# A change to a kernel

A Trainium2 kernel in Tile. Each change is traced through the code before it is run; then its result is given, and at the end why.

## The inputs

From the reference program:

~~~python
D_MODEL = 1024
BATCH = 1
SEQ = 256
DEPTH = 2
MEM_LEN = 256
RMS_EPS = 1e-6
ROPE_THETA = 500000.0
ROPE_FRACTION = 4
Q_BLOCK = 128
MOBA_HEADS = 6
MOBA_DIM = 64
MOBA_BLOCK = 256
MOBA_TOPK = 3
MOBA_Q_BLOCK = 64
DIFF_HEADS = 4
DIFF_QK_DIM = 32
DIFF_V_DIM = 64
SB_HEADS = 6
SB_DIM = 64
XATTN_HEADS = 4
XATTN_DIM = 128
MOBA_W = MOBA_HEADS * MOBA_DIM
DIFF_QK_W = DIFF_HEADS * 2 * DIFF_QK_DIM
DIFF_W = DIFF_HEADS * DIFF_V_DIM
SB_W = SB_HEADS * SB_DIM
D_MIX = MOBA_W + DIFF_W + SB_W
IN_SPLIT_SIZES = (MOBA_W, MOBA_W, MOBA_W, MOBA_W,
                  DIFF_QK_W, DIFF_QK_W, DIFF_W, DIFF_W,
                  SB_W, SB_W, SB_W, SB_W)
D_IN = 4 * MOBA_W + 2 * DIFF_QK_W + 2 * DIFF_W + 4 * SB_W
XATTN_W = XATTN_HEADS * XATTN_DIM
CHUNK = 64
N_META = 16
META_PAD = CHUNK - N_META
HEAD_DIM = 64
A_HEADS = 8
IDX_HEADS = 8
IDX_DIM = 64
DSA_MAX_K = 256
A_QBLK = 64
B_HEADS = 8
B_VDIM = 2 * HEAD_DIM
C_HEADS = 8
C_KV_HEADS = 2
C_WINDOW = 128
D_WIDTH = 512
D_FF = 2816
def setup_inputs(seed=0):
    out = dict(first_inputs(seed))
    for name, value in second_inputs(seed + 1).items():
        if name != "x":
            out[name + "_2"] = value
    return out
def setup_inputs(seed=0):
    import zlib
    import numpy as np
    out = dict(_drawn_inputs(seed))
    spreads = {}
    factors = {'diff_lambda_q1': 5.412,
     'diff_head_norm_g': 3.951,
     'xattn_norm_g': 7.955,
     'mem_norm_g': 5.571,
     'ev_a_q_norm_2': 8.0,
     'ev_a_k_norm_2': 8.0,
     'od_c_q_norm_2': 8.0,
     'od_c_k_norm_2': 8.0,
     'od_c_sinks_2': 8.0,
     'od_d_scale_2': 3.012}
    for name, (base, spread) in spreads.items():
        noise = np.random.default_rng([zlib.crc32(name.encode()), seed]).standard_normal(out[name].shape)
        drawn = base * np.exp(spread * noise) if base else spread * noise
        out[name] = __import__('jax').numpy.asarray(drawn.astype(out[name].dtype))
    for name, factor in factors.items():
        out[name] = (out[name] * factor).astype(out[name].dtype)
    return out
~~~

## The kernel

This version passes the check below. Parts that the changes do not touch are left out, as marked.

~~~python
import math
from contextlib import ExitStack
import numpy as np
import concourse.bass as bass
import concourse.tile as tile
from concourse import mybir
from concourse._compat import with_exitstack
F32 = mybir.dt.float32
F32R = mybir.dt.float32r
BF16 = mybir.dt.bfloat16
I32 = mybir.dt.int32
AF = mybir.ActivationFunctionType
OP = mybir.AluOpType
AX = mybir.AxisListType
PSUM = bass.MemoryType.PSUM
P = 128
# ... lines 17 to 19 left out
T1 = 256
META = 16
# ... lines 22 to 27 left out
INV64 = [1.0, 0.193922758102417, 0.03760603070259094, 0.00729266507551074,
         0.001414213445968926, 0.00027424818836152554, 5.3182957344688475e-05,
         1.0313385246263351e-05]
INV32 = [1.0, 0.03760603070259094, 0.001414213445968926, 5.3182957344688475e-05]
# ... lines 32 to 43 left out
TWO_PI = 6.28125, 0.0019350051879882812, 3.019916050561733e-07
TURN = 12582912.0
G_ATTN, G_XATTN, G_MEM, G_FINAL, G_FFN1, G_MIX, G_FFN2, G_DSCALE, G_HEADS = (
    0, 16, 32, 48, 56, 72, 88, 104, 108)
G_ROWS = 114
def shape_constants():
    cols, at, n, part = [], {}, 0, []
    def put(name, a):
        nonlocal n
        a = np.asarray(a, np.float32)
        full = np.zeros((P, a.shape[1]), np.float32)
        full[: a.shape[0]] = a
        at[name] = (n, a.shape[1])
        cols.append(full)
        n += a.shape[1]
# ... lines 59 to 82 stand in the diff
    part.append(n)
    t = np.arange(T2)
    ang = t[None, :].astype(np.float32) * np.asarray(INVR, np.float32)[p % 32][:, None]
    put("rcos", np.cos(ang.astype(np.float64)))
    put("rsin", np.sin(ang.astype(np.float64)))
    chunk = (t + 48) // 64
    adm, win = [], []
    for q0, nq, nk, _ in SEGS:
        qc, kc = chunk[q0 : q0 + nq, None], chunk[None, :nk]
        adm.append(np.where(kc <= qc, 0.0, NEG))
        win.append(np.where((t[None, :nk] < META) | ((kc <= qc) & (kc >= qc - 2)), 0.0, NEG))
    adm, win = np.concatenate(adm, 1), np.concatenate(win, 1)
    put("adm", adm)
    put("adm2", 2 * adm + NEG)
    put("win", win)
    gam = np.log(1.0 - 2.0 ** (-5.0 - np.arange(8)))
# ... lines 99 to 105 stand in the diff
        self.name, self.kt, self.step, self.tokens, self.ncols = name, kt, step, tokens, ncols
        kk = min(8, 2048 // step)
        self.groups = []
        for g in range(0, ncols, step):
            n = min(step, ncols - g)
            self.groups.append((g, n, [(w, k0, min(kk, kt - k0), c0 + g, n) for k0 in range(0, kt, kk)]))
class Norm:
    def __init__(self, m, t, g0, t0=0):
        self.m, self.t, self.g0, self.t0 = m, t, g0, t0
        self.xs = [None] * KD
        self.acc = self.row = self.col = None
    def add(self, k, h):
# ... lines 118 to 121 left out
    def square(self, h, k):
# ... lines 123 to 125 left out
        if self.acc is None:
# ... lines 127 to 129 left out
        if k == KD - 1:
            m.spawn(self.stats(), 2)
            m.hold = lambda: self.row is not None
    def stats(self):
        m, nc, t = self.m, self.m.nc, self.t
        tk = m.toks(t)
        ps = m.pt()
        for i, t0 in enumerate(tk):
            nc.tensor.matmul(ps[:, i : i + 1], self.acc[:, t0 : t0 + P], m.c("ones")[:, :1], start=True, stop=True)
        self.col = m.mean_rsqrt(ps, len(tk), D, keep=True)
        yield 2
        self.row = m.spread(self.col, t)
class Model:
    def __init__(self, ctx, tc, io, out, probe=None):
        self.tc, self.nc, self.io, self.out = tc, tc.nc, io, out
        self.probe = probe or (lambda name, ap: None)
        pool = lambda name, **k: ctx.enter_context(tc.tile_pool(name=name, bufs=1, **k))
        self.cp, self.wp, self.ap, self.pp = pool("c"), pool("w"), pool("a"), pool("p", space=PSUM)
        self.now, self.tasks, self.lanes, self.evacs, self.lates, self.hold = 0, [], [], [], [], None
        self.plan = self.make_plan()
# ... lines 150 to 155 stand in the diff
    def lane(self, gens, width, stagger):
        self.lanes.append([list(gens), width, stagger, [], -99])
    def late(self, fn):
        self.lates.append(fn)
    @staticmethod
    def step(task, now):
        try:
            task[0] = now + (next(task[1]) or 1)
            return True
        except StopIteration:
            return False
    def tick(self):
        self.now += 1
        lates, self.lates = self.lates, []
        if self.hold is not None:
            self.run_tasks()
        if self.hold is None or self.hold():
# ... lines 173 to 179 left out
        for lane in self.lanes:
            gens, width, stagger, active, last = lane
            lane[3] = active = [t for t in active if t[0] > self.now or self.step(t, self.now)]
            if gens and len(active) < width and self.now >= last + stagger:
                task = [self.now, gens.pop(0)]
                lane[4] = self.now
                if self.step(task, self.now):
                    active.append(task)
# ... lines 188 to 193 left out
    def until(self, cond):
        for _ in range(400):
# ... lines 196 to 199 left out
    def fm(self, t=T2, dt=F32):
        return self.ap.tile([P, t], dt, tag="fm", name="fm", bufs=FM_BUFS)
    def vt(self, n=512):
        return self.ap.tile([P, n], F32, tag="vt", name="vt", bufs=VT_BUFS)
    def wide(self):
        halves = self.vt(), self.vt()
        return lambda c0, n: halves[c0 // 512][:, c0 % 512 : c0 % 512 + n]
    def small(self, n=48, dt=F32):
        return self.ap.tile([P, n], dt, tag="small", name="small", bufs=SMALL_BUFS)
    def kept(self, n=24):
        return self.ap.tile([P, n], F32, tag="kept", name="kept", bufs=8)
    def keep(self, n, name, dt=F32):
        return self.cp.tile([P, n], dt, name=name)
    def ps(self, tag, bufs):
        return self.pp.tile([P, 512], F32, tag=tag, name=tag, bufs=bufs)
    def pm(self):
        return self.ps("pm", 3)
    def pa(self):
        return self.ps("pa", 2)
    def pt(self):
        return self.ps("pt", 2)
    def po(self):
        return self.ps("po", 1)
    def c(self, name, rows=P):
        c0, n = AT[name]
        return self.const[:rows, c0 : c0 + n]
    def gain(self, i):
        return self.gains[:, i : i + 1]
    def make_plan(self):
        io, plan = self.io, []
        def put(*a, **k):
            plan.append(Proj(*a, **k))
        for l in range(DEPTH):
            w, kv = io["w_in"][l], io["w_xkv"]
            put("mqk", w, 0, 768, KD)
            put("mv", w, 768, 384, KD, 384, True)
            put("dv", w, 2048, 256, KD, 256, True)
            put("dqk", w, 1536, 512, KD)
            put("sv", w, 3328, 384, KD, 384, True)
            put("sqk", w, 2560, 768, KD)
            put("mg", w, 1152, 384, KD)
            put("dg", w, 2304, 256, KD)
            put("sg", w, 3712, 384, KD)
            if l == 0:
                put("memk", kv[0], 0, 512, KD)
# ... lines 245 to 261 left out
        for name, c0, n in (("ik", 2048, 72), ("iq", 1536, 512), ("av", 1024, 512), ("aqk", 0, 1024),
                            ("bv", 3144, 1024), ("bqk", 2120, 1024), ("bg", 4168, 1024)):
            put(name, w, c0, n, KD)
        put("ev", io["ev_w_out_2"][0], 0, D, 12)
        ffn(0, 2)
        ffn(1, 1)
        w = io["od_w_in_2"][0]
        for name, c0, n in (("ckv", 512, 256), ("cq", 0, 512), ("dx", 768, 512)):
            put(name, w, c0, n, KD)
        put("od", io["od_w_out_2"][0], 0, D, KD)
        ffn(1, 2)
        return plan
    def load_weights(self, pieces=1):
        w, k0, nk, c0, n = self.chunks[len(self.raws)]
        raw = self.wp.tile([P, 2048], F32, tag="raw", name="raw", bufs=3)[:, : nk * n].rearrange("p (k c) -> p k c", k=nk)
        for k in range(0, nk, nk // pieces):
            part = slice(k, k + nk // pieces)
            self.nc.sync.dma_start(raw[:, part], w[(k0 + k) * P : (k0 + part.stop) * P, c0 : c0 + n].rearrange("(k p) c -> p k c", p=P))
        self.raws.append(raw)
    def feed_weights(self, count):
        nc = self.nc
        for _ in range(count):
            i = len(self.parts)
            if self.parts and self.parts[-1][2] is not None:
# ... lines 286 to 289 left out
            if i == len(self.parts):
                while len(self.raws) <= min(i, len(self.chunks) - 1):
# ... lines 292 to 295 left out
                half = slice(0, nk // 2)
                self.parts.append([hi, lo, nk // 2])
            else:
                hi, lo, at = self.parts[i]
                half = slice(at, nk)
                self.parts[i][2] = None
            raw = self.raws[i][:, half]
            nc.scalar.activation(hi[:, half], raw, AF.Copy)
            low = lambda: nc.vector.tensor_sub(lo[:, half], raw, hi[:, half].bitcast(F32))
            if half.start:
# ... lines 306 to 312 left out
    def use_weights(self):
        i = self.used
        self.until(lambda: len(self.parts) > i and self.parts[i][2] is None and not self.lates or len(self.parts) > i + 1)
        return self.parts[i][:2]
    def split(self, x, t, into, at, scalar=None, now=False):
        nc = self.nc
        hi, lo = self.fm(t, F32R), self.fm(t, F32R)
        if scalar is None:
            nc.scalar.activation(hi, x, AF.Copy)
        else:
            nc.scalar.activation(hi, x, AF.Copy, scale=scalar)
        def low():
            if scalar is None:
                nc.vector.tensor_sub(lo, x, hi.bitcast(F32))
            else:
                nc.vector.scalar_tensor_tensor(lo, x, scalar, hi.bitcast(F32), op0=OP.mult, op1=OP.subtract)
            into[at] = (hi, lo)
        low() if now else self.late(low)
    def project(self, name, xs, evac, t=T2, t0=0):
        nc = self.nc
        job = next(self.plan)
        assert job.name == name, (job.name, name)
        for g, n, chunks in job.groups:
            outs = [(m, min(P, n - m)) for m in range(0, n, P)] if not job.tokens else [(0, P), (P, P)]
            pss = [self.pm() for _ in outs]
            for _, k0, nk, _, _ in chunks:
                hi, lo = self.use_weights()
                for i, ((m, mc), ps) in enumerate(zip(outs, pss)):
                    for half in (range(0, (nk + 1) // 2), range((nk + 1) // 2, nk)):
                        for k in half:
                            self.until(lambda: xs[k0 + k] is not None)
                            xh, xl = xs[k0 + k]
                            for j in range(3):
                                if job.tokens:
                                    a = (xh, xh, xl)[j][:, m : m + P]
                                    b = (hi, lo, hi)[j][:, k]
                                    o = ps[:, :n]
                                else:
# ... lines 351 to 358 stand in the diff
                            if k0 + nk == job.kt:
                                if job.tokens:
                                    self.evacs.append(lambda i=i, ps=ps: evac(i, g, n, ps))
                                else:
                                    self.evacs.append(lambda m=m, mc=mc, ps=ps: evac((g + m) // P, mc, ps))
                        self.tick()
    def newton(self, v, y, a):
        nc = self.nc
        nc.vector.tensor_single_scalar(y.bitcast(I32), v.bitcast(I32), 1, op=OP.logical_shift_right)
        nc.vector.tensor_scalar(y.bitcast(I32), y.bitcast(I32), -1.0, float(0x5F3759DF), op0=OP.mult, op1=OP.add)
        for _ in range(3):
            nc.vector.scalar_tensor_tensor(a, y, -0.5, y, op0=OP.mult, op1=OP.mult)
            nc.vector.tensor_mul(a, a, v)
            nc.vector.scalar_tensor_tensor(y, a, 1.5, y, op0=OP.add, op1=OP.mult)
    def rsqrt(self, v, n, keep=False):
        y = self.kept()[:, :n] if keep else self.small()[:, :n]
        self.newton(v, y, self.small()[:, :n])
# ... lines 376 to 378 left out
    def mean_rsqrt(self, ps, n, dim, keep=False):
        v = self.small()[:, :n]
        self.nc.vector.tensor_scalar(v, ps[:, :n], 1.0 / dim, EPS, op0=OP.mult, op1=OP.add)
        return self.rsqrt(v, n, keep)
    def spread(self, col, t):
        nc = self.nc
        ps = self.pt()
        for i, t0 in enumerate(self.toks(t)):
            nc.tensor.transpose(ps[:, t0 : t0 + P], col[:, i : i + 1].to_broadcast([P, P]), self.c("ident"))
        row = self.fm(t)
        nc.scalar.activation(row, ps[:, :t], AF.Copy)
        return row
    def head_factors(self, tiles, t, per, got):
        nc = self.nc
        sqs = []
        for x in tiles:
            sq = self.fm(t)
            nc.scalar.activation(sq, x, AF.Square)
            sqs.append(sq)
        yield 1
        ps = self.pt()
        n, nh = 32 * len(tiles), 2 * len(tiles)
        for j, sq in enumerate(sqs):
            nc.tensor.matmul(ps[32 * j : 32 * j + 32, :t], self.c("sums" if per == 2 else "ones"), sq, start=True, stop=True)
        x = self.fm(t)
        nc.scalar.activation(x[:n], ps[:n, :t], AF.Copy)
        yield 1
        ps = self.pt()
        tk = self.toks(t)
        for i, t0 in enumerate(tk):
            self.transposed(x[:n, t0 : t0 + P], n, ps[:, i * P : i * P + n])
        v = self.small()[:, : nh * len(tk)]
        nc.vector.tensor_scalar(
            v.rearrange("p (i h) -> p i h", h=nh),
            ps[:, : len(tk) * P].rearrange("p (i h r) -> p i h r", r=16, h=8)[:, :, :nh, 0],
            per / P, EPS, op0=OP.mult, op1=OP.add)
        col = self.rsqrt(v, nh * len(tk))
        yield 2
        ps = self.pt()
        for i, t0 in enumerate(tk):
            self.transposed(col[:, i * nh : (i + 1) * nh], P, ps[:nh, t0 : t0 + P])
        hi, lo = self.fm(t, F32R)[:nh], self.fm(t, F32R)[:nh]
        nc.scalar.activation(hi, ps[:nh, :t], AF.Copy)
        nc.vector.tensor_sub(lo, ps[:nh, :t], hi.bitcast(F32))
        yield 2
        for j in range(len(tiles)):
            ps = self.pt()
            sel = self.headsel[:nh, j * P : (j + 1) * P]
# ... lines 427 to 431 left out
    def exps(self, ps, segs, scale, init=None):
        nc = self.nc
        out, m, s = self.vt(), self.small(4), self.small(4)
        for i, (c0, n, mask) in enumerate(segs):
            o = out[:, c0 : c0 + n]
            nc.vector.tensor_tensor_reduce(
                o, ps[:, c0 : c0 + n], mask, scale=-scale, scalar=3e38 if init is None else init,
                op0=OP.add, op1=OP.min, accum_out=m[:, i : i + 1])
            nc.scalar.activation(o, o, AF.Exp, scale=-1.0, bias=m[:, i : i + 1], accum_out=s[:, i : i + 1])
        return out, m, s
    def over(self, out, segs, s):
        nc = self.nc
        r = self.small(4)
        nc.vector.reciprocal(r[:, : len(segs)], s[:, : len(segs)])
        for i, (c0, n, _) in enumerate(segs):
            o = out[:, c0 : c0 + n]
            nc.vector.tensor_scalar_mul(o, o, r[:, i : i + 1])
    def causal_scores(self, q, k, ps, strict=False):
# ... lines 450 to 454 left out
    def causal_flip(self, p):
        nc = self.nc
        pt = self.pt()
        for i in range(3):
            nc.tensor.transpose(pt[:, i * P : (i + 1) * P], p[:, i * P : (i + 1) * P], self.c("ident"))
        pts = self.vt()
        nc.scalar.activation(pts[:, :384], pt[:, :384], AF.Copy)
        return pts
    def causal_pair(self, pts, v, c0, got):
        nc = self.nc
        po = self.po()
        for i, p in enumerate(pts):
            nc.tensor.matmul(po[64 * i : 64 * i + 64, :T1], v[0][:, c0 + 64 * i : c0 + 64 * i + 64], p[:, :T1], start=True, stop=False)
        for i, p in enumerate(pts):
            nc.tensor.matmul(po[64 * i : 64 * i + 64, P:T1], v[1][:, c0 + 64 * i : c0 + 64 * i + 64], p[:, T1 : T1 + P], start=False, stop=True)
        got(po[:, :T1])
    def causal_segs(self):
        cm = self.c("causal")
        return (0, P, cm[:, P:]), (P, T1, cm)
    def scalar_copy(self, out, x):
        self.nc.scalar.activation(out, x, AF.Copy)
    def transposed(self, src, rows, dst):
        self.nc.tensor.transpose(dst, src, self.c("ident")[:rows, :rows])
    def setup(self):
        nc, io = self.nc, self.io
        self.const = self.keep(CONST.shape[1], "const")
        cut = [0, *PARTS, CONST.shape[1]]
        def constants(i):
            nc.sync.dma_start(self.const[:, cut[i] : cut[i + 1]], io["const"][:, cut[i] : cut[i + 1]])
# ... lines 484 to 491 stand in the diff
                for a in range(2):
# ... lines 493 to 530 stand in the diff
            (nc.vector.tensor_copy if name == "x" else self.scalar_copy)(tile_, ps[:, :T1])
            self.tx[name].append(tile_)
# ... lines 533 to 569 stand in the diff
            norm.add(k, by_features("x", k))
# ... lines 571 to 590 stand in the diff
            self.neglam = self.keep(2, "neglam")
            for i in range(2):
                nc.vector.tensor_mul(prod, lam[:, 2 * i], lam[:, 2 * i + 1])
                nc.vector.tensor_reduce(e[:, 2 * i : 2 * i + 2], prod.rearrange("p (l d) -> p l d", l=2), axis=AX.X, op=OP.add)
            nc.scalar.activation(e, e, AF.Exp)
            yield 1
            nc.vector.tensor_sub(self.neglam, e[:, 2:4], e[:, 0:2])
            for l in range(DEPTH):
                nc.vector.tensor_scalar_add(self.neglam[:, l : l + 1], self.neglam[:, l : l + 1], -self.lam_init(l))
                i = G_HEADS + 4 + l
                nc.vector.tensor_scalar_mul(self.gain(i), self.gain(i), 1.0 - self.lam_init(l))
            self.sinks, self.negsinks = sinks, self.keep(8, "negsinks")
            nc.vector.tensor_scalar_mul(self.negsinks, sinks, -1.0)
# ... lines 604 to 609 stand in the diff
                self.transposed(meta[k // 4][:, (k % 4) * P : (k % 4 + 1) * P], META, ps[:, k * META : (k + 1) * META])
            nc.vector.tensor_copy(self.meta, ps[:, : KD * META].rearrange("p (k t) -> p k t", k=KD))
            self.metahi, self.metalo = (
                self.keep(KD * META, n, F32R).rearrange("p (k t) -> p k t", k=KD) for n in ("metahi", "metalo"))
            sq = self.fm()
            for k in range(KD):
                gain = self.gain(G_FFN1 + k)
                nc.scalar.activation(self.metahi[:, k], self.meta[:, k], AF.Copy, scale=gain)
                nc.vector.scalar_tensor_tensor(self.metalo[:, k], self.meta[:, k], gain, self.metahi[:, k].bitcast(F32),
                                               op0=OP.mult, op1=OP.subtract)
            nc.scalar.activation(sq[:, : KD * META].rearrange("p (k t) -> p k t", k=KD), self.meta, AF.Square)
            self.metasq = self.keep(META, "metasq")
            nc.vector.tensor_reduce(self.metasq, sq[:, : KD * META].rearrange("p (k t) -> p t k", k=KD), axis=AX.X, op=OP.add)
            yield 1
            acc = None
            for k in range(KD):
                x = by_features("mem", k)
                yield 1
                sq = self.fm(T1)
                nc.scalar.activation(sq, x, AF.Square)
                if acc is None:
                    acc = sq
                else:
                    nc.gpsimd.tensor_add(acc, acc, sq)
            yield 3
            ps = self.pt()
            for i in range(2):
                nc.tensor.matmul(ps[:, i : i + 1], acc[:, i * P : (i + 1) * P], self.c("ones")[:, :1], start=True, stop=True)
            col = self.mean_rsqrt(ps, 2, D, keep=True)
# ... lines 639 to 645 stand in the diff
        return 0.8 - 0.6 * math.exp(-0.3 * l)
    def rotate(self, ps, t, perm, cos, sin, into, at):
        nc = self.nc
        x, a, out = (self.fm(t) for _ in range(3))
        hi, lo = self.fm(t, F32R), self.fm(t, F32R)
        nc.scalar.activation(hi, ps[:, :t], AF.Copy)
        nc.scalar.activation(x, ps[:, :t], AF.Copy)
        nc.vector.tensor_sub(lo, ps[:, :t], hi.bitcast(F32))
        nc.gpsimd.tensor_mul(a, x, cos)
        def rest():
            pr = self.pt()
            nc.tensor.matmul(pr[:, :t], self.perms[perm], hi, start=True, stop=False)
            nc.tensor.matmul(pr[:, :t], self.perms[perm], lo, start=False, stop=True)
            nc.vector.tensor_mul(x, pr[:, :t], sin)
            nc.gpsimd.tensor_add(out, a, x)
            into[at] = out
            return
            yield
        self.spawn(rest(), 1)
    def silu(self, ps, t, row, got):
        nc = self.nc
        x, th = self.fm(t), self.fm(t)
        nc.vector.scalar_tensor_tensor(x, ps[:, :t], 0.5, row, op0=OP.mult, op1=OP.mult)
        nc.scalar.activation(th, x, AF.Tanh)
        def rest():
            nc.vector.scalar_tensor_tensor(th, th, 1.0, x, op0=OP.add, op1=OP.mult)
            got(th)
        self.late(rest)
    def hybrid(self, l, hs, norm, after):
        nc = self.nc
        xs = norm.xs
        tables = []
        self.hold = lambda: len(tables) == 2
        def fold():
            while norm.row is None or len(self.rope) < 2:
                yield 1
            for c, s in self.rope:
                cr, sr = self.fm(T1), self.fm(T1)
                nc.gpsimd.tensor_mul(cr, c, norm.row)
                nc.gpsimd.tensor_mul(sr, s, norm.row)
                tables.append((cr, sr))
        self.spawn(fold(), 1)
        def rotated(name, tiles, perm, which):
            self.project(name, xs, lambda m, mc, ps: self.rotate(ps, T1, perm, *tables[which], tiles, m), T1)
        def values(name):
            v = [self.vt(), self.vt()]
            def evac(i, g, n, ps):
                nc.scalar.activation(v[i][:, g : g + n], ps[:, :n], AF.Copy, scale=norm.col[:, i : i + 1])
# ... lines 694 to 697 left out
        def merge(j):
            while gates[j] is None:
# ... lines 700 to 703 left out
        def done(j, po):
            o = self.fm(T1)
            nc.scalar.activation(o, po, AF.Copy)
            outs[j] = o
        def moba(j):
            while mqk[3 + j] is None:
                yield 1
            ps_ = []
            for i in range(2):
                ps, sl = self.pa(), slice(64 * i, 64 * i + 64)
                self.causal_scores(mqk[j][sl], mqk[3 + j][sl], ps)
                ps_.append(self.exps(ps, segs, 0.125))
# ... lines 716 to 718 left out
            for p, _, s in ps_:
                self.over(p, segs, s)
            yield 1
            pts = []
            for p, _, _ in ps_:
                pts.append(self.causal_flip(p))
                yield 1
            yield 1
            self.causal_pair(pts, mv, P * j, lambda po: done(j, po))
            yield 1
            yield from merge(j)
        mqk = [None] * 6
        rotated("mqk", mqk, "perm64", 0)
        mv = values("mv")
# ... lines 733 to 739 stand in the diff
                pr = []
                for c in range(2):
                    ps, sl = self.pa(), slice(64 * i + 32 * c, 64 * i + 32 * c + 32)
                    self.causal_scores(dqk[j][sl], dqk[2 + j][sl], ps)
                    pr.append(self.exps(ps, segs, 32**-0.5))
                    yield 1
                yield 1
                (p0, _, s0), (p1, _, s1) = pr
                r0, r1 = self.small(4), self.small(4)
                nc.vector.reciprocal(r0[:, :2], s0[:, :2])
                nc.vector.reciprocal(r1[:, :2], s1[:, :2])
                nc.vector.tensor_scalar_mul(r1[:, :2], r1[:, :2], self.neglam[:, l : l + 1])
                for n, (c0, nn, _) in enumerate(segs):
                    a, b = p0[:, c0 : c0 + nn], p1[:, c0 : c0 + nn]
                    nc.vector.tensor_scalar_mul(b, b, r1[:, n : n + 1])
                    nc.vector.scalar_tensor_tensor(a, a, r0[:, n : n + 1], b, op0=OP.mult, op1=OP.add)
                yield 1
                pts.append(self.causal_flip(p0))
                yield 1
            yield 1
            self.causal_pair(pts, dv, P * j, lambda po: done(3 + j, po))
            yield 1
            g = self.gain(G_HEADS + 4 + l)
            def got(_, rows):
                nc.vector.scalar_tensor_tensor(outs[3 + j], outs[3 + j], g, rows, op0=OP.mult, op1=OP.mult)
            yield from self.head_factors([outs[3 + j]], T1, 2, got)
            yield from merge(3 + j)
        dv = values("dv")
        dqk = [None] * 4
# ... lines 769 to 775 stand in the diff
                ps, sl = self.pa(), slice(64 * i, 64 * i + 64)
                self.causal_scores(sqk[j][sl], sqk[3 + j][sl], ps, strict=True)
                e = self.vt()
                nc.scalar.activation(e[:, :384], ps[:, :384], AF.Exp, scale=0.125)
                es.append(e)
                yield 1
            for e in es:
                a, beta, inc = self.vt(), self.vt(), self.vt()
                n = 384
                nc.vector.tensor_scalar(a[:, :n], e[:, :n], 1e30, 1.0, op0=OP.min, op1=OP.add)
                nc.vector.reciprocal(a[:, :n], a[:, :n])
                nc.vector.scalar_tensor_tensor(beta[:, :n], e[:, :n], 1e30, a[:, :n], op0=OP.min, op1=OP.mult)
                for c0, n in ((0, P), (P, T1)):
                    nc.vector.tensor_tensor_scan(
                        inc[:, c0 : c0 + n][:, ::-1], a[:, c0 : c0 + n][:, ::-1], e[:, c0 : c0 + n][:, ::-1],
                        initial=1.0, op0=OP.mult, op1=OP.bypass)
                for c0, n in ((0, P), (P, T1)):
                    nc.gpsimd.tensor_mul(beta[:, c0 : c0 + n - 1], beta[:, c0 : c0 + n - 1], inc[:, c0 + 1 : c0 + n])
                bs.append(beta)
                yield 2
            pts = []
            for b in bs:
                pts.append(self.causal_flip(b))
                yield 1
            yield 1
            self.causal_pair(pts, sv, P * j, lambda po: done(5 + j, po))
            yield 1
            yield from merge(5 + j)
        sqk = [None] * 6
        def evac_s(m, mc, ps):
            o = self.fm(T1)
            nc.vector.tensor_mul(o, ps[:, :T1], norm.row)
            sqk[m] = o
        sv = values("sv")
        self.lane([stick(j) for j in range(3)], 2, 6)
        if l == 0:
            self.spawn(self.mem_operand(0), 6)
        self.project("sqk", xs, evac_s, T1)
        for name, j in (("mg", 0), ("dg", 3), ("sg", 5)):
            def evac_g(m, mc, ps, j=j):
                def got(o):
                    gates[j + m] = o
                self.silu(ps, T1, norm.row, got)
            self.project(name, xs, evac_g, T1)
        if l == 0:
            self.memory(0, "memk")
            self.memory(0, "memv")
            self.spawn(self.mem_operand(1), 4)
        self.residual("wout", merged, hs, T1, after)
    def residual(self, name, xs, hs, t, after, factor=None, t0=0):
        nc = self.nc
        def evac(m, mc, ps):
            h = hs[m][:, t0 : t0 + t]
            if factor is None:
                nc.vector.tensor_add(h, ps[:, :t], h)
            else:
                nc.vector.scalar_tensor_tensor(h, ps[:, :t], factor, h, op0=OP.mult, op1=OP.add)
            after.add(m, hs[m])
        self.project(name, xs, evac, t)
        self.until(lambda: not self.evacs)
    def mem_operand(self, l):
        for k in range(KD):
            self.split(self.tx["mem"][k], T1, self.memxs[l], k, self.gain(G_MEM + 8 * l + k))
            yield 1
    def memory(self, l, name):
        nc = self.nc
        if l not in self.memkv:
            self.memkv[l] = [None] * 4, [self.vt(), self.vt()]
        xs, (keys, v) = self.memxs[l], self.memkv[l]
        col, row = self.memstats
        def evac(m, mc, ps):
            o = self.fm(T1)
            nc.vector.tensor_mul(o, ps[:, :T1], row)
            keys[m] = o
        def evac_v(i, g, n, ps):
            nc.scalar.activation(v[i][:, g : g + n], ps[:, :n], AF.Copy, scale=col[:, i : i + 1])
        self.project(name, xs, evac if name == "memk" else evac_v, T1)
    def cross(self, l, hs, norm, after):
# ... lines 854 to 857 left out
        def head(h):
            while qs[h] is None:
                yield 1
            q = qs[h]
            sc = self.pa()
# ... lines 863 to 876 left out
            pt = self.pt()
# ... lines 878 to 886 left out
            po = self.po()
# ... lines 888 to 904 left out
    def hidden(self, norm):
        nc, t = self.nc, norm.t
        act, gates = [None] * KF, [None] * KF
        for j in range(KF // 2):
# ... lines 909 to 912 left out
            def evac_u(m, mc, ps, j=j):
                u = self.fm(t)
                nc.vector.tensor_mul(u, ps[:, :t], norm.row)
                def rest():
                    while gates[2 * j + m] is None:
                        yield 1
                    nc.vector.tensor_mul(u, u, gates[2 * j + m])
                    self.split(u, t, act, 2 * j + m)
                    gates[2 * j + m] = None
# ... lines 922 to 936 left out
    def by_tokens(self, tiles, toks, out):
        nc = self.nc
        for k0 in range(0, len(tiles), 4):
            part = tiles[k0 : k0 + 4]
# ... lines 941 to 947 left out
    def flip_pair(self, ps_):
        nc = self.nc
        small = self.vt()
        out = []
        for p in ps_:
            pt = self.pt()
# ... lines 954 to 959 left out
        pt = self.pt()
# ... lines 961 to 965 left out
    def pv_pair(self, flipped, v, c0s):
        nc = self.nc
        small, big = flipped
        po = self.po()
        for which in range(3):
# ... lines 971 to 980 left out
    def even(self, hs, norm, after):
# ... lines 982 to 1057 left out
        def first():
# ... lines 1059 to 1061 left out
            by = lambda a, n=8: a[:META, : n * META].rearrange("p (h k) -> p h k", h=n)
# ... lines 1063 to 1092 left out
        def sparse(j):
# ... lines 1094 to 1109 left out
            po = self.pv_pair(fl, v, (128 * j, 128 * j + 64))
# ... lines 1111 to 1115 left out
        tables = self.fm(), self.fm()
# ... lines 1117 to 1130 left out
        def retention(h0):
# ... lines 1132 to 1134 left out
            for h in (h0, h0 + 1):
# ... lines 1136 to 1138 left out
                sc = self.vt()
# ... lines 1140 to 1144 left out
            for h, sc in zip((h0, h0 + 1), scs):
                po = self.po()
# ... lines 1147 to 1176 left out
    def odd(self, hs, norm, after):
# ... lines 1178 to 1214 left out
        def window(j):
# ... lines 1216 to 1235 left out
            po = self.pv_pair(fl, v, (64 * (j // 2), 64 * (j // 2)))
# ... lines 1237 to 1280 left out
    def run(self, stop=None):
# ... lines 1282 to 1295 left out
        for l in range(DEPTH):
            after = Norm(self, T2, G_MIX + 8 * l)
            self.feed(hs, norm, after)
            self.probe(f"ffn1_{l}", hs)
            norm, after = after, Norm(self, (T2, T1)[l], G_FFN2 + 8 * l, (0, META)[l])
            (self.even, self.odd)[l](hs, norm, after)
            self.probe(f"mixer_{l}", hs)
            if l == 0:
                norm, after = after, Norm(self, T2, G_FFN1 + 8)
# ... lines 1305 to 1308 left out
class Join(Norm):
# ... lines 1310 to 1312 left out
    def add(self, k, h):
# ... lines 1314 to 1316 left out
        nc.scalar.activation(hi[:, META:], h, AF.Copy, scale=gg)
        nc.scalar.activation(sq1[:, META:], h, AF.Square)
        nc.scalar.activation(sq[:, META:], h, AF.Square, scale=m.gain(G_FINAL + k))
# ... lines 1320 to 1327 left out
        def low():
            nc.vector.scalar_tensor_tensor(lo[:, META:], h, gg, hi[:, META:].bitcast(F32), op0=OP.mult, op1=OP.subtract)
# ... lines 1330 to 1332 left out
            self.h1.append(h)
        m.late(low)
        if k == KD - 1:
            m.spawn(self.stats(), 2)
            m.hold = lambda: self.row is not None
    def stats(self):
        m, nc = self.m, self.m.nc
        tk = m.toks(T2)
        ps = m.pt()
        for i, t0 in enumerate(tk):
            for j, acc in enumerate((self.acc1, self.acc)):
                nc.tensor.matmul(ps[:, 3 * j + i : 3 * j + i + 1], acc[:, t0 : t0 + P], m.c("ones")[:, :1], start=True, stop=True)
        col1 = m.mean_rsqrt(ps, 3, D, keep=True)
        nc.vector.memset(col1[:META, 0:1], 1.0)
        v = m.small(4)[:, :3]
        nc.vector.tensor_mul(v, ps[:, 3:6], col1)
        nc.vector.tensor_mul(v, v, col1)
        nc.vector.tensor_scalar(v, v, 1.0 / D, EPS, op0=OP.mult, op1=OP.add)
# ... lines 1351 to 1353 left out
        self.row = m.spread(self.col, T2)
        yield 4
        row1 = m.spread(col1, T2)
        for k, h in enumerate(self.h1):
            yield 2
            x = m.fm()
            nc.gpsimd.tensor_copy(x[:, :META], m.meta[:, k])
            nc.vector.scalar_tensor_tensor(x[:, META:], h, m.gain(G_FINAL + k), row1[:, META:], op0=OP.mult, op1=OP.mult)
            self.hs[k] = x
@with_exitstack
def whole_kernel(ctx: ExitStack, tc: tile.TileContext, io, out):
    Model(ctx, tc, io, out).run()
_INS = [
    "x", "mem", "positions", "attn_norm_g", "w_in", "w_out", "diff_lambda_q1", "diff_lambda_k1",
    "diff_lambda_q2", "diff_lambda_k2", "diff_head_norm_g", "xattn_norm_g", "mem_norm_g", "w_xq",
    "w_xkv", "w_xo", "final_norm_g", "meta_tokens_2", "ffn1_norm_2", "ffn1_w_in_2", "ffn1_w_out_2",
    "mix_norm_2", "ffn2_norm_2", "ffn2_w_in_2", "ffn2_w_out_2", "ev_w_in_2", "ev_a_q_norm_2",
    "ev_a_k_norm_2", "ev_w_out_2", "od_w_in_2", "od_c_q_norm_2", "od_c_k_norm_2", "od_c_sinks_2",
    "od_d_mix_2", "od_d_scale_2", "od_w_out_2",
]
def kernel(**inputs):
    import concourse.bacc as _bacc
# ... lines 1376 to 1382 stand in the diff
    with tile.TileContext(nc) as tc:
        whole_kernel(tc, io, out)
    r = _run(nc, [arrays], core_ids=[0])
    return r.results[0]["out"]
~~~

## The check

Each version is built for the chip and then run in the instruction-level simulator with its race detector on. The run must end, and the outputs must be finite and agree with the reference within bounds. A version can fail by a data race, a semaphore race, a deadlock, NaN or inf, wrong values, a read of memory that it has not written, or a refusal by the build. The simulator fills memory that was never written with NaN and refuses most reads of bytes that still belong to an earlier tile. Tile gives a tile its slot at its first write; tiles of one tag take their slots in the order in which the code first writes them, while other ready work may be reordered; a deadlock over slots is found when the kernel is built.

## Change 1, to the kernel above

~~~diff
--- before.py
+++ after.py
@@ -59,24 +59,9 @@
     p = np.arange(P)
     put("ident", np.eye(P))
     put("ones", np.ones((P, 32)))
-    inv = np.zeros((P, 2), np.float32)
-    perm = np.zeros((3, P, P))
-    for which, (dim, half, table) in enumerate(((64, 8, INV64), (32, 4, INV32), (64, 32, None))):
-        for m in range(P):
-            d = m % dim
-            if d < 2 * half:
-                if table:
-                    inv[m, which] = table[d % half]
-                if d < half:
-                    perm[which, m + half, m] = -1.0
-                else:
-                    perm[which, m - half, m] = 1.0
-    put("inv", inv)
+    put("inv", np.tile(np.asarray(INV64 + INV32)[None], (P, 1)))
     part.append(n)
-    for which, name in enumerate(("perm64", "perm32", "permr")):
-        put(name, perm[which])
     put("sums", p[:, None] // 64 == np.arange(32)[None] // 16)
-    put("heads", p[:, None] == np.arange(512)[None] // 64)
     causal = np.where(p[None, :] <= p[:, None], 0.0, NEG)
     put("causal", np.concatenate([np.zeros((P, P)), causal], 1))
     put("strict", np.where(p[None, :] < p[:, None], 0.0, NEG))
@@ -99,7 +84,24 @@
     rel = t[None, :] - p[:, None]
     dec = [np.where(rel >= 0, np.exp(np.maximum(rel, 0) * g) * 0.125, 0.0) for g in gam]
     return np.concatenate(cols, 1), at, part, np.stack(dec).astype(np.float32)
+def passing_constants():
+    p = np.arange(P)
+    perm = np.zeros((3, P, P))
+    spread = np.zeros((4, P, P))
+    for which, (dim, half) in enumerate(((64, 8), (32, 4), (64, 32))):
+        for m in range(P):
+            d = m % dim
+            if d < 2 * half:
+                perm[which, m + half if d < half else m - half, m] = -1.0 if d < half else 1.0
+            if which < 2:
+                row = 8 * which + d % half
+                spread[2 * which, 12 + row if d < 2 * half else 24, m] = 1.0
+                if d < 2 * half:
+                    spread[2 * which + 1, row, m] = 1.0
+    heads = p[:, None] == np.arange(512)[None] // 64
+    return np.stack([np.concatenate([*perm, np.zeros((P, P))], 1), np.concatenate(spread, 1), heads]).astype(np.float32)
 CONST, AT, PARTS, DECAY = shape_constants()
+PASSING = passing_constants()
 FM_BUFS, VT_BUFS, SMALL_BUFS = 76, 16, 14
 class Proj:
     def __init__(self, name, w, c0, ncols, kt, step=256, tokens=False):
@@ -150,6 +152,7 @@
         self.chunks = [c for p in self.plan for _, _, cs in p.groups for c in cs]
         self.raws, self.parts, self.used, self.ahead = [], [], 0, 0
         self.plan = iter(self.plan)
+        self.first, self.small_done = True, False
         self.memxs, self.memkv = [[None] * KD, [None] * KD], {}
     def spawn(self, gen, delay=1):
         self.tasks.append([self.now + delay, gen])
@@ -351,8 +354,11 @@
                                     a = (hi, hi, lo)[j][:, k, m : m + mc]
                                     b = (xh, xl, xh)[j][:, t0 : t0 + t]
                                     o = ps[:mc, :t]
-                                nc.tensor.matmul(o, a, b, start=(k0 + k == 0 and j == 0),
-                                                 stop=(k0 + k == job.kt - 1 and j == 2))
+                                ins = nc.tensor.matmul(o, a, b, start=(k0 + k == 0 and j == 0),
+                                                       stop=(k0 + k == job.kt - 1 and j == 2))
+                                if self.first:
+                                    self.tc.keep_in_program_order(ins)
+                                    self.first = False
                         if half.stop == nk:
                             if i == len(outs) - 1:
                                 self.used += 1
@@ -484,8 +490,8 @@
         constants(0)
         ga = self.vt()[:16, :P]
         nc.scalar.dma_start(ga, io["attn_norm_g"].rearrange("l (k p) -> (l k) p", p=P))
-        pos = self.fm(T1, I32)
-        nc.scalar.dma_start(pos, io["positions"][0].partition_broadcast(P))
+        pos = self.small(2, I32)
+        nc.scalar.dma_start(pos, io["positions"][0].rearrange("(a p) -> p a", p=P))
         raws = {"x": [self.vt() for _ in range(4)], "mem": [self.vt() for _ in range(4)]}
         def load(name):
             for half in range(2):
@@ -493,38 +499,47 @@
                     nc.sync.dma_start(raws[name][2 * half + a], io[name][0, a * P : (a + 1) * P, half * 512 : half * 512 + 512])
         load("x")
         self.load_weights(2)
+        tables = [self.vt() for _ in range(3)]
+        for i in range(2):
+            nc.sync.dma_start(tables[i], io["passing"][i])
         self.load_weights()
         constants(1)
         self.load_weights()
-        load("mem")
         g = self.vt()[:, :P]
         lam = self.vt()[:, :256].rearrange("p (i c) -> p i c", i=4)
         sinks = self.keep(8, "sinks")
         meta = [self.vt()[:META], self.vt()[:META]]
         def vectors():
             nc.vector.memset(g, 0.0)
-            for at, name in ((G_MEM, "mem_norm_g"), (G_XATTN, "xattn_norm_g"),
-                             (G_FFN1, "ffn1_norm_2"), (G_MIX, "mix_norm_2"), (G_FFN2, "ffn2_norm_2")):
-                nc.gpsimd.dma_start(g[at : at + 16], io[name].rearrange("l (k p) -> (l k) p", p=P))
-            nc.gpsimd.dma_start(g[G_FINAL : G_FINAL + 8], io["final_norm_g"].rearrange("(k p) -> k p", p=P))
-            nc.gpsimd.dma_start(g[G_DSCALE : G_DSCALE + 4], io["od_d_scale_2"].rearrange("l (k p) -> (l k) p", p=P))
+            load("mem")
+            yield 1
+            todo = [(g[at : at + 16], io[name].rearrange("l (k p) -> (l k) p", p=P)) for at, name in (
+                (G_MEM, "mem_norm_g"), (G_XATTN, "xattn_norm_g"), (G_FFN1, "ffn1_norm_2"), (G_MIX, "mix_norm_2"),
+                (G_FFN2, "ffn2_norm_2"))]
+            todo.append((g[G_FINAL : G_FINAL + 8], io["final_norm_g"].rearrange("(k p) -> k p", p=P)))
+            todo.append((g[G_DSCALE : G_DSCALE + 4], io["od_d_scale_2"].rearrange("l (k p) -> (l k) p", p=P)))
             heads = [io[n][0:1] for n in ("ev_a_q_norm_2", "ev_a_k_norm_2", "od_c_q_norm_2", "od_c_k_norm_2")]
             heads += [io["diff_head_norm_g"][l : l + 1] for l in range(DEPTH)]
             for i, a in enumerate(heads):
-                nc.gpsimd.dma_start(g[G_HEADS + i : G_HEADS + i + 1].rearrange("p (r d) -> p r d", r=2),
-                                    a.unsqueeze(1).to_broadcast([1, 2, 64]))
+                todo.append((g[G_HEADS + i : G_HEADS + i + 1].rearrange("p (r d) -> p r d", r=2),
+                             a.unsqueeze(1).to_broadcast([1, 2, 64])))
             for i, n in enumerate(("q1", "k1", "q2", "k2")):
-                nc.gpsimd.dma_start(lam[:, i], io[f"diff_lambda_{n}"].rearrange("l d -> (l d)").partition_broadcast(P))
-            nc.gpsimd.dma_start(sinks, io["od_c_sinks_2"][0].partition_broadcast(P))
+                todo.append((lam[:, i], io[f"diff_lambda_{n}"].rearrange("l d -> (l d)").partition_broadcast(P)))
+            todo.append((sinks, io["od_c_sinks_2"][0].partition_broadcast(P)))
             for half in range(2):
-                nc.gpsimd.dma_start(meta[half], io["meta_tokens_2"][:, half * 512 : half * 512 + 512])
+                todo.append((meta[half], io["meta_tokens_2"][:, half * 512 : half * 512 + 512]))
+            todo.append((tables[2], io["passing"][2]))
+            for i, (a, b) in enumerate(todo):
+                nc.sync.dma_start(a, b)
+                if i % 2:
+                    yield 1
         self.gains = self.keep(G_ROWS, "gains")
         ps = self.pt()
         self.transposed(ga, 16, ps[:, :16])
         nc.vector.tensor_copy(self.gains[:, :16], ps[:, :16])
         self.tx = {"x": [], "mem": []}
         def by_features(name, k):
-            ps = self.pt()
+            ps = (self.pm, self.pm, self.pm, self.pa, self.pa, self.pt, self.pt, self.po)[k]() if name == "x" else self.pt()
             for a in range(2):
                 self.transposed(raws[name][2 * (k // 4) + a][:, (k % 4) * P : (k % 4 + 1) * P], P, ps[:, a * P : (a + 1) * P])
             tile_ = self.fm(T1)
@@ -533,37 +548,50 @@
             return tile_
         self.rope = []
         self.perms = {}
-        for name in ("perm64", "perm32"):
+        for name in ("perm64", "perm32", "permr"):
             self.perms[name] = self.keep(P, name, F32R)
         def angles():
-            posf = self.fm(T1)
-            eng = nc.gpsimd
+            eng = nc.vector
+            posf = self.small(2)
             eng.tensor_copy(posf, pos)
-            rs = []
+            r, k, kh, sc = self.small(24), self.small(24), self.small(24), self.small(50)
+            by = lambda a: a.rearrange("p (a f) -> p a f", a=2)
+            eng.tensor_mul(by(r), self.c("inv").unsqueeze(1).to_broadcast([P, 2, 12]),
+                           posf.unsqueeze(2).to_broadcast([P, 2, 12]))
+            eng.tensor_scalar(k, r, 1.0 / (2 * math.pi), TURN, op0=OP.mult, op1=OP.add)
+            eng.tensor_scalar_add(k, k, -TURN)
+            eng.tensor_scalar(kh, k, 2.0**-12, TURN, op0=OP.mult, op1=OP.add)
+            eng.tensor_scalar(kh, kh, -TURN, 4096.0, op0=OP.add, op1=OP.mult)
+            eng.tensor_sub(k, k, kh)
+            for part in TWO_PI:
+                for a in (kh, k):
+                    eng.scalar_tensor_tensor(r, a, -part, r, op0=OP.mult, op1=OP.add)
+            eng.tensor_scalar(r, r, 3.1415925, -3.1415925, op0=OP.min, op1=OP.max)
+            sins, coss = by(sc)[:, :, 0:12], by(sc)[:, :, 12:24]
+            nc.scalar.activation(sins, by(r), AF.Sin)
+            nc.scalar.activation(coss, by(r), AF.Sin, scale=0.5)
+            eng.tensor_mul(coss, coss, coss)
+            eng.tensor_scalar(coss, coss, -2.0, 1.0, op0=OP.mult, op1=OP.add)
+            eng.memset(by(sc)[:, :, 24:25], 1.0)
+            yield 2
+            ps = self.pt()
             for i in range(2):
-                r, k, kh, m = self.fm(T1), self.fm(T1), self.fm(T1), self.fm(T1)
-                eng.tensor_scalar(r, posf, self.c("inv")[:, i : i + 1], None, op0=OP.mult)
-                eng.tensor_scalar(k, r, 1.0 / (2 * math.pi), TURN, op0=OP.mult, op1=OP.add)
-                eng.tensor_scalar(k, k, -TURN, None, op0=OP.add)
-                eng.tensor_scalar(kh, k, 2.0**-12, TURN, op0=OP.mult, op1=OP.add)
-                eng.tensor_scalar(kh, kh, -TURN, 4096.0, op0=OP.add, op1=OP.mult)
-                eng.tensor_sub(k, k, kh)
-                for part in TWO_PI:
-                    for a in (kh, k):
-                        eng.tensor_scalar(m, a, part, None, op0=OP.mult)
-                        eng.tensor_sub(r, r, m)
-                eng.tensor_scalar(r, r, 3.1415925, -3.1415925, op0=OP.min, op1=OP.max)
-                rs.append(r)
-            yield 1
-            for name in ("perm64", "perm32"):
-                nc.gpsimd.tensor_copy(self.perms[name], self.c(name))
-            for r in rs:
-                s, c = self.fm(T1), self.fm(T1)
-                nc.scalar.activation(s, r, AF.Sin)
-                nc.scalar.activation(c, r, AF.Sin, scale=0.5)
-                nc.gpsimd.tensor_mul(c, c, c)
-                nc.gpsimd.tensor_scalar(c, c, -2.0, 1.0, op0=OP.mult, op1=OP.add)
-                self.rope.append((c, s))
+                self.transposed(by(sc)[:, i], P, ps[:25, i * P : (i + 1) * P])
+            rows = self.fm(T1)
+            eng.tensor_copy(rows[:25], ps[:25, :T1])
+            for i, name in enumerate(("perm64", "perm32", "permr")):
+                nc.gpsimd.tensor_copy(self.perms[name], tables[0][:, i * P : (i + 1) * P])
+            yield 1
+            full = []
+            for i in range(4):
+                ps = self.pt()
+                nc.tensor.matmul(ps[:, :T1], tables[1][:25, i * P : (i + 1) * P], rows[:25], start=True, stop=True)
+                t = self.fm(T1)
+                nc.scalar.activation(t, ps[:, :T1], AF.Copy)
+                full.append(t)
+                if i % 2:
+                    yield 1
+            self.rope += [tuple(full[:2]), tuple(full[2:])]
         norm = Norm(self, T1, G_ATTN)
         self.spawn(angles(), 1)
         for k in range(KD):
@@ -571,20 +599,18 @@
             self.tick()
         self.ahead = 2
         def rest():
-            vectors()
-            yield 8
+            yield from vectors()
+            yield 4
             ps = self.pt()
             self.transposed(g, P, ps[:, :P])
             nc.vector.tensor_copy(self.gains[:, 16:], ps[:, 16:G_ROWS])
-            self.perms["permr"] = self.keep(P, "permr", F32R)
-            nc.vector.tensor_copy(self.perms["permr"], self.c("permr"))
             yield 1
             constants(2)
             self.identb, self.strictb = self.keep(P, "identb", BF16), self.keep(P, "strictb", BF16)
             nc.vector.tensor_copy(self.identb, self.c("ident"))
             nc.vector.tensor_copy(self.strictb, self.c("strict"))
             self.headsel = self.keep(512, "headsel", F32R)
-            nc.vector.tensor_copy(self.headsel, self.c("heads"))
+            nc.vector.tensor_copy(self.headsel, tables[2])
             yield 1
             prod = self.fm()[:, :64]
             e = self.small()[:, :4]
@@ -604,6 +630,7 @@
             self.gains2 = self.keep(KD, "gains2")
             nc.vector.tensor_mul(self.gains2, self.gains[:, G_FINAL : G_FINAL + KD], self.gains[:, G_FFN1 : G_FFN1 + KD])
             yield 1
+            self.small_done = True
             self.meta = self.keep(KD * META, "meta").rearrange("p (k t) -> p k t", k=KD)
             ps = self.pt()
             for k in range(KD):
@@ -639,7 +666,7 @@
             yield 3
             self.memstats = col, self.spread(col, T1)
         self.memstats = None
-        self.spawn(rest(), 12)
+        self.spawn(rest(), 6)
         return norm
     @staticmethod
     def lam_init(l):
@@ -733,7 +760,7 @@
         self.until(lambda: not self.evacs)
         self.lane([moba(j) for j in range(3)], 2, 5)
         def diff(j):
-            while dqk[2 + j] is None:
+            while dqk[2 + j] is None or not self.small_done:
                 yield 1
             pts = []
             for i in range(2):
@@ -769,7 +796,7 @@
         self.lane([diff(j) for j in range(2)], 2, 6)
         rotated("dqk", dqk, "perm32", 1)
         def stick(j):
-            while sqk[3 + j] is None:
+            while sqk[3 + j] is None or not self.small_done:
                 yield 1
             bs, es = [], []
             for i in range(2):
@@ -1376,7 +1403,7 @@
     from concourse.bass_utils import run_bass_kernel_spmd as _run
     nc = _bacc.Bacc("TRN2", target_bir_lowering=False, num_devices=1)
     arrays = {f"in_{n}": np.ascontiguousarray(inputs[n]) for n in _INS}
-    arrays["in_const"], arrays["in_decay"] = CONST, DECAY
+    arrays["in_const"], arrays["in_decay"], arrays["in_passing"] = CONST, DECAY, PASSING
     io = {n[3:]: nc.dram_tensor(n, a.shape, mybir.dt.from_np(a.dtype), kind="ExternalInput").ap()
           for n, a in arrays.items()}
     out = nc.dram_tensor("out", (1, T1, D), F32, kind="ExternalOutput").ap()
~~~

### Trace

1. The diff, in order.
- Constants: `inv` becomes 12 columns; the perms and `heads` leave `const`; `passing_constants` builds [3, 128, 512].
- Model: new `first` and `small_done`.
- `project`: the first matmul goes to `keep_in_program_order`.
- `setup`: `pos` becomes a `small` of 2 columns; three `vt` tables are added; `load("mem")` moves into `vectors`, which becomes a generator whose DMAs go on sync.
- `by_features` for x takes pm, pm, pm, pa, pa, pt, pt, po.
- `angles` works on 24 columns, transposes, then spreads by matmul.
- `rest` yields more and is spawned at 6; `headsel` comes from `tables[2]`; `small_done` is set there.
- `diff` and `stick` wait on `small_done`.
- `in_passing` is added to the arrays.

2. Constant columns. `PARTS` is cut after `ident`, `ones`, `inv`, so `constants(0)` covers all that `angles` reads from `const`. `sums`, `causal` and `strict` stay before the next `part.append(n)`, so `constants(1)` carries them. The visible readers of the removed names, `self.c("heads")`, `self.c("permr")` and `self.c(name)` for perm64 and perm32, are all replaced.

3. Do the perms agree with the old ones? Old: `perm[which, m + half, m] = -1.0` for d < half, else `perm[which, m - half, m] = 1.0`. New: the index and value are chosen by the same test. For which=0, m=0 this gives [8,0] = -1; m=8 gives [0,8] = 1; m=70 (d=6) gives [78,70] = -1. They are identical. The stack is three [128,512] arrays, and `io["passing"][i]` matches a `vt` of 512 columns.

4. Angle arithmetic. `pos` is loaded with "(a p) -> p a", so partition p holds positions p and 128+p. `r` is [128, 2, 12]. The reduction is `(a * -part) + r`, the old mult and sub folded. Sine fills columns 0..11, cosine 12..23 as 1 - 2 sin²(r/2), and the memset fills column 24. `by(sc)` splits 50 as 2 x 25, so all 25 columns are written before the transpose.

5. Spread. The transpose of [128,25] lands in `ps[:25, i*P:(i+1)*P]`, and `rows[:25]` copies 256 columns. The matmul contracts 25 partitions: `tables[1][:25, ...]` by `rows[:25]`, both starting at partition 0. For which=0, m=3: cos picks row 12+3, sin picks row 3. For m=20 (d=20 ≥ 16), cos picks row 24 (one) and sin picks nothing, so 0. For which=1, m=127 (d=31), again one and zero. For m=5, d%4=1, cos row 12+9=21, sin row 9, which is `INV32[1]`. `full` is cos, sin, cos, sin, and `self.rope` receives (c, s) pairs, as `fold` unpacks them. Each result is one product with 1.0, so nothing accumulates wrongly.

6. Are engine and memory legal? The new PSUM reads are VectorE `eng.tensor_copy(rows[:25], ...)` and ScalarE copies. GpSimd copies only `tables[0]` into `perms`, SBUF to SBUF. The small operations all start at partition 0, so no quadrant mismatch exists. The `pos` DMA has a strided last dimension, which the Trainium skill describes as one descriptor per element: 256 in all, slow but far below the 65,535 limit.

7. PSUM slots. The x transposes use 3+2+2+1 = 8 tiles over eight banks. `angles` takes six `pt` tiles (one transpose, four spreads, plus those of x), each with its reader traced before the second-next `pt`. The first project `pm` tiles wait for x copies that precede them. `keep_in_program_order` orders a matmul after earlier instructions only, and none of those printed depends on it; its inside is not shown.

8. `vt` slots, limit 16. First writes go ga, x×4, tables 0 and 1, then g, mem×4, lam, meta×2, tables 2: 16 in all. ga has its last reader before the setup loop, x and tables 0, 1 inside it, ticks 1 to 8. Later DMAs therefore find slots.

9. Can the lanes jam against `rest`? Let S be the tick at which `rest` is spawned. g and mem come at S+6; 21 entries in `todo` give ten yields, so the last DMA is at S+17. Around S+17 the held tiles are g, mem 4, lam, meta 2, table 2 (9), mv 2, dv 2 (13), plus two of the first moba (15). The second moba's first exps takes the 16th, and its next waits for the first moba's `causal_pair`. That call writes PSUM `po`, with no `vt` needed, so the slot comes back. Near S+22, with sv 2 added and g released, the count again reaches 16 with two flips of a moba; its pair frees them, and the `headsel` copy and `prod` multiplication free table 2 and lam without a `vt`. `diff` and `stick`, gated to S+25, ask later. No cycle appears in the printed lines.

10. New waits. `small_done` is set only by `rest`, which depends on neither lane, so both loops end. Its cost: `neglam`, `headsel`, `identb` and `strictb` are all traced before it is true, which is what `diff` and `stick` need.

11. Is `self.tx["mem"][k]` there for `mem_operand(0)`? Old: first mem tile at S+12+8+5 = S+25. New: S+6, +1, +10, +4, then five yields, giving S+26. It is one tick later. `mem_operand(0)` is spawned after mqk (6 ticks), mv (4), dv (2), dqk (4), sv (4), so at least S+20, and runs from S+26 at one k per tick, as does `rest`, which is earlier in the task list. Any extra tick in `use_weights` or `until(lambda: not self.evacs)` widens this. It holds, narrowly.

12. And `col, row = self.memstats`? New: S+40 against S+39. The bare project ticks to `memory(0, "memk")` are 20 + 6 + 3 + 2 + 3 = 34, so the passing code already gains at least five from waits not countable here (lines 173 to 199 are partly left out). Only one tick of that margin is used. The exact margin is not printed, so this stays a residual risk rather than a finding.

13. Race question: the sync DMAs into `g` follow its memset on VectorE. Tile tracks the write after write, and `self.transposed(g, ...)` reads after all rows are traced. `tables[2]` is written by the last `todo` entry and read by the `headsel` copy five ticks later in program order, so the dependency is recorded. `gains` columns 16 and up are written at S+21, before `mem_operand` reads them.

14. Weighing. Values agree, slots have releases, and operands are legal. The riskiest new access is `tables[1][:25, ...]` by `rows[:25]`; `nc.sync.dma_start(tables[i], io["passing"][i])` and the copy into `rows[:25]` close it. What remains is the one-tick slip before `memstats`, which would stop the build, and the unseen builder call. A pass is forecast.

Verdict before the run: it passes the check (chance of passing: 68 in 100).

### Result

The version passed the check.

## Why change 1 passed

A near version read memory that it had not written, or went out of bounds:

~~~text
RuntimeError: Attempt to read data for sbuf tensor neglam_1048 (id: 206) accessed memory that's uninitialized
~~~

From that version to this one:

~~~diff
--- before.py
+++ after.py
@@ -153,5 +153,5 @@
         self.raws, self.parts, self.used, self.ahead = [], [], 0, 0
         self.plan = iter(self.plan)
-        self.first = True
+        self.first, self.small_done = True, False
         self.memxs, self.memkv = [[None] * KD, [None] * KD], {}
     def spawn(self, gen, delay=1):
@@ -530,7 +530,8 @@
                 todo.append((meta[half], io["meta_tokens_2"][:, half * 512 : half * 512 + 512]))
             todo.append((tables[2], io["passing"][2]))
-            for a, b in todo:
+            for i, (a, b) in enumerate(todo):
                 nc.sync.dma_start(a, b)
-                yield 1
+                if i % 2:
+                    yield 1
         self.gains = self.keep(G_ROWS, "gains")
         ps = self.pt()
@@ -630,4 +631,5 @@
             nc.vector.tensor_mul(self.gains2, self.gains[:, G_FINAL : G_FINAL + KD], self.gains[:, G_FFN1 : G_FFN1 + KD])
             yield 1
+            self.small_done = True
             self.meta = self.keep(KD * META, "meta").rearrange("p (k t) -> p k t", k=KD)
             ps = self.pt()
@@ -759,5 +761,5 @@
         self.lane([moba(j) for j in range(3)], 2, 5)
         def diff(j):
-            while dqk[2 + j] is None:
+            while dqk[2 + j] is None or not self.small_done:
                 yield 1
             pts = []
@@ -795,5 +797,5 @@
         rotated("dqk", dqk, "perm32", 1)
         def stick(j):
-            while sqk[3 + j] is None:
+            while sqk[3 + j] is None or not self.small_done:
                 yield 1
             bs, es = [], []
~~~

The easiest break is `self.neglam`, read in `diff` by `nc.vector.tensor_scalar_mul(r1[:, :2], r1[:, :2], self.neglam[:, l : l + 1])` and written by the generator `rest`. Both are Python tasks stepped by ticks. Whichever is stepped first is written first into the program, and a reader written first finds no earlier write to depend on. That follows from the code; the message shows the consequence.

With S the tick where `rest` is spawned, the old code wrote `neglam` at S+23. This version paces 21 entries with ten yields and writes it at S+24. The near version yielded after every entry, which puts the write at S+35, and `diff` waited only for `dqk[2 + j]`. The projections before `dqk` take at least 12 + 8 + 4 = 24 ticks, so the third `dqk` output is due near S+30 and the `neglam` read a few ticks later, likely ahead of S+35. Its run stopped at `neglam_1048 ... uninitialized`.

Here `while dqk[2 + j] is None or not self.small_done` holds `diff` until `self.small_done = True`, a step after the `neglam` writes and the gain scaling beside them. The order no longer rests on tick counts; the halved yields also bring the write forward. The old kernel had only its timing to protect it.

On a chip. No chip run of this version is shown, and a pass in the simulator leaves that open.

The trace in hindsight. The forecast was right. Step 10 decided it, closing `neglam` with `small_done`, though step 14 ranked another access as riskiest.

`self.tick()` stands inside the `half` loop, so each output of a chunk costs two ticks.
- Step 11, "mqk (6 ticks), mv (4), dv (2), dqk (4), sv (4), so at least S+20": 12, 8, 4, 8, 8, at least S+40, so not "narrowly".
- Step 12, "20 + 6 + 3 + 2 + 3 = 34": 40 + 12 + 6 + 4 + 6 = 68, against S+40; no hidden waits are needed.
- Step 9, "dv 2" at S+17 and "sv 2" near S+22: those projections start no earlier than S+20 and S+32, and the `moba` lane, counted with two tiles at S+17, opens only after mv, no earlier than S+20.
- Step 7, "six `pt` tiles": `angles` takes five.

The builder call and `causal_scores` were unseen; the pass settles the build and slot doubts.

To carry over. When constants move into a task that yields more often, check that each reader in another task is held by a flag set after the write, instead of by how many ticks the work between happens to take.
